# A change to a kernel

A Trainium2 kernel in Tile. Each change is traced through the code before it is run; then its result is given, and at the end why.

## The inputs

From the reference program:

~~~python
D_MODEL = 1024
BATCH = 1
SEQ = 1024
DEPTH = 1
HEAD_DIM = 64
D_A = D_MODEL // 4
D_B = 3 * D_MODEL // 8
D_C = 3 * D_MODEL // 8
D_MIX = D_A + D_B + D_C
N_HEADS_A = D_A // HEAD_DIM
N_BLOCKS_B = D_B // HEAD_DIM
N_HEADS_C = D_C // HEAD_DIM
CHUNK = 128
CONV_B = 4
LRU_C = 8.0
LORA_W = 64
LORA_A = 64
LORA_G = 128
D_FF = 2816
CONV_FF = 3
N_MOD = 6
EPS = 1e-6
LN_EPS = 1e-5
GN_EPS = 64e-5
P_A = 2 * D_A
P_B = 2 * D_B
P_C = 3 * D_C + LORA_W + LORA_A + LORA_G
P_IN = P_A + P_B + P_C
_first_inputs = first_inputs
_narrow_inputs = first_inputs
CHUNK_2 = 64
D_MIX_2 = D_MODEL
S5_WIDTH = D_MIX_2 // 2
S5_GROUP = 16
S5_GROUPS = S5_WIDTH // S5_GROUP
S5_STATE = 64
S5_DT_MIN = 0.001
S5_DT_MAX = 0.1
RET_WIDTH = D_MIX_2 - S5_WIDTH
RET_HEADS = 4
RET_DV = RET_WIDTH // RET_HEADS
RET_DK = RET_DV // 2
D_IN = S5_WIDTH + 2 * RET_HEADS * RET_DK + 2 * RET_WIDTH
CONV_W = 3
ROPE_BASE = 10000.0
DEEPNORM_ALPHA = (2.0 * DEPTH) ** 0.25
DEEPNORM_BETA = (8.0 * DEPTH) ** -0.25
def setup_inputs(seed=0):
    out = dict(first_inputs(seed))
    for name, value in second_inputs(seed + 1).items():
        if name != "x":
            out[name + "_2"] = value
    return out
def setup_inputs(seed=0):
    import zlib
    import numpy as np
    out = dict(_drawn_inputs(seed))
    spreads = {}
    factors = {'rwkv_k_k': 2.694, 's5_lambda_re_2': 3.237, 's5_glu_b_2': 8.0, 's5_out_gain_2': 4.303}
    for name, (base, spread) in spreads.items():
        noise = np.random.default_rng([zlib.crc32(name.encode()), seed]).standard_normal(out[name].shape)
        drawn = base * np.exp(spread * noise) if base else spread * noise
        out[name] = __import__('jax').numpy.asarray(drawn.astype(out[name].dtype))
    for name, factor in factors.items():
        out[name] = (out[name] * factor).astype(out[name].dtype)
    return out
~~~

## The kernel

This version passes the check below. Parts that the changes do not touch are left out, as marked.

~~~python
import math
from contextlib import ExitStack
from itertools import chain
import numpy as np
import concourse.bass as bass
from concourse import mybir
F32 = mybir.dt.float32
F32R = mybir.dt.float32r
AF = mybir.ActivationFunctionType
ALU = mybir.AluOpType
PSUM = bass.MemoryType.PSUM
DRAM = bass.MemoryType.DRAM
P = 128
D = 1024
S = 1024
# ... lines 16 to 22 stand in the diff
DECAY = -math.exp(-0.5)
ALPHA = 2.0 ** 0.25
_PAR = [
    ("c", 8), ("b_mod", 48), ("norm_mix", 8), ("norm_ffn", 8), ("norm_final", 8),
    ("lru_conv_w", 12), ("lru_conv_b", 3), ("lru_b_a", 3), ("lru_b_x", 3), ("lru_lambda", 3),
    ("sgu_ln_g", 2), ("sgu_ln_b", 2), ("rwkv_mu", 11), ("rwkv_w0", 3), ("rwkv_a0", 3),
    ("rwkv_k_k", 3), ("rwkv_k_a", 3), ("rwkv_r_k", 3), ("rwkv_ln_w", 3), ("rwkv_ln_b", 3),
    ("ffn_conv_w", 66), ("ffn_conv_b", 22),
    ("s5_d_2", 4), ("s5_glu_b_2", 4), ("s5_out_gain_2", 4), ("ret_gn_gain_2", 4),
    ("ln1_g_2", 8), ("ln1_b_2", 8), ("ffn_conv_w_2", 66), ("ffn_conv_b_2", 22),
# ... lines 33 to 40 left out
def _constants():
# ... lines 42 to 45 left out
    def put(name, a):
        off[name] = (sum(c.shape[1] for c in cols), a.shape[1])
        cols.append(np.ascontiguousarray(a.astype(f)))
    put("ident", np.eye(P))
    head = (i[:, None] // 64) == (i[None, :] // 64)
    put("ones", np.ones((P, P)))
# ... lines 52 to 59 left out
    blocks = (i[:, None] // 32) == (i[None, :] // 32)
    put("bm", blocks)
# ... lines 62 to 68 left out
    sm = np.ones((P, 64))
    sm[:, 0] = 0.0
    put("scanm", sm)
    put("eps", np.tile(np.array([[EPS, LN_EPS, GN_EPS]]), (P, 1)))
# ... lines 73 to 100 left out
def _down(w):
    out = []
    a = 0
    for gs in GROUPS:
        fw = 1024 // gs
        blk = w[a * P:(a + gs) * P].reshape(gs, P, D // fw, fw).transpose(2, 1, 0, 3)
        out.append(blk.reshape(D // fw, P, 1024))
        a += gs
# ... lines 109 to 112 left out
def layout(inp):
# ... lines 114 to 116 left out
    for n, k in _PAR:
# ... lines 118 to 120 left out
        par.append(a)
# ... lines 122 to 129 left out
    A["w_out"] = _wtiles(np.roll(g["w_out"][0], 384, 0), list(range(8)))
# ... lines 131 to 134 left out
    for n, nm in enumerate(("lru_w_a", "lru_w_x")):
# ... lines 136 to 141 left out
    A["up1"] = _wtiles(g["ffn_w_up"][0], list(range(44)))
    A["down1"] = _down(g["ffn_w_down"][0])
    w = g["w_in_2"][0]
    A["w_in2"] = _wtiles(np.concatenate([w[:, 512:1024], w[:, 1536:], w[:, :512]], 1), list(range(12)))
# ... lines 146 to 149 left out
    st = lambda a, b: np.ascontiguousarray(np.concatenate([a, b], 0))
    lr, li = g["s5_lambda_re_2"][0].T, g["s5_lambda_im_2"][0].T
    dt = np.broadcast_to(g["s5_log_step_2"][0][None, :], (64, 32))
    A["s5lam"] = np.concatenate([st(lr, lr), st(li, li), st(dt, dt)], 1)
    br, bi = (g[n][0].transpose(1, 0, 2).reshape(64, 512) for n in ("s5_b_re_2", "s5_b_im_2"))
    cr, ci = (g[n][0].transpose(2, 0, 1).reshape(64, 512) for n in ("s5_c_re_2", "s5_c_im_2"))
    A["s5b"] = np.concatenate([st(br, bi), st(bi, br)], 1)
    A["s5c"] = np.concatenate([st(cr, ci), st(ci, cr)], 1)
# ... lines 158 to 164 left out
    A["w_out2"] = _wtiles(g["w_out_2"][0], list(range(8)))
    A["up2"] = _wtiles(g["ffn_w_up_2"][0], list(range(44)))
    A["down2"] = _down(g["ffn_w_down_2"][0])
    return A
class K:
    def __init__(self, tc, A, ctx, dbg=None):
        self.tc, self.nc, self.A, self.ctx = tc, tc.nc, A, ctx
        self.dbgs = dbg or {}
        pool = lambda name, bufs=1, **k: ctx.enter_context(tc.tile_pool(name=name, bufs=bufs, **k))
# ... lines 174 to 176 left out
        self.wp = pool("wp", 3)
        self.gp = pool("gp", 5)
# ... lines 179 to 184 left out
        self.con_t = self.cst.tile([P, CONST.shape[1]], F32, name="con")
# ... lines 186 to 191 left out
    def con(self, name):
        o, k = COFF[name]
        return self.con_t[:, o:o + k]
    def small(self, n, name):
        return self.cst.tile([P, n], F32, name=name, tag=name)
    def m2(self, name="m2", w=512, dt=F32):
        return self.mp.tile([P, 528], dt, name=name, tag="m2")[:, 0:w]
# ... lines 199 to 202 left out
    def mt(self, w, name, bufs=2):
        return self.mp.tile([P, w], F32, name=name, tag=name, bufs=bufs)
    def x4(self, n, w=512):
        return self.mp.tile([P, 520], F32, name=f"x4{n}", tag=f"x4{n}", bufs=1)[:, 0:w]
    def ps(self, name="px"):
        return self.px.tile([P, 512], F32, name=name, tag="px")
    def pmm(self, name="pm"):
        return self.pm.tile([P, 512], F32, name=name, tag="pm")
# ... lines 211 to 214 left out
            self.nc.sync.dma_start(self.dbgs[name], ap)
    def load(self, src):
        raw = self.wp.tile([P, 1024], F32, name="wr", tag="wr", bufs=2)
        self.nc.sync.dma_start(raw, src)
        return raw
    def unit(self, src, raw=None):
        nc = self.nc
        raw = self.load(src) if raw is None else raw
        h = self.wp.tile([P, 1024], F32R, name="wh", tag="wh")
        l = self.wp.tile([P, 1024], F32R, name="wl", tag="wl")
# ... lines 225 to 230 stand in the diff
        l = self.ap.tile([P, T], F32R, name="al", tag="a")
        nc.scalar.copy(h, src)
        nc.vector.tensor_sub(l, src, h.bitcast(F32))
        return h, l
    def mm3(self, ps, w, x, start, stop):
        mm = self.nc.tensor.matmul
        mm(ps, w[1], x[0], start=start, stop=False)
        mm(ps, w[0], x[1], start=False, stop=False)
        mm(ps, w[0], x[0], start=False, stop=stop)
    def gemm(self, u, xs, ps=None):
        ps = self.pmm() if ps is None else ps
        n = len(xs)
        for k, x in enumerate(xs):
            sl = slice(k * P, k * P + P)
            self.mm3(ps, (u[0][:, sl], u[1][:, sl]), x, k == 0, k == n - 1)
        return ps
# ... lines 247 to 267 stand in the diff
        nc = self.nc
        acc = self.gp.tile([P, T], F32, name="sq", tag="sq", bufs=1)
        for k, x in enumerate(tiles):
            if k == 0:
                nc.scalar.square(acc, x)
            else:
                t = self.gp.tile([P, T], F32, name="sqt", tag="cv")
                nc.scalar.square(t, x)
                (eng or nc.vector).tensor_add(acc, acc, t)
        return acc
    def norm_mod(self, tiles, G, SH, rb=None):
        out = []
        rb = self.rstd(self.sumsq(tiles), EPS) if rb is None else rb
        nc = self.nc
        for k, x in enumerate(tiles):
            t = self.gp.tile([P, T], F32, name="nt", tag="cv")
            nc.vector.scalar_tensor_tensor(t, x, G[:, k:k + 1], rb, op0=ALU.mult, op1=ALU.mult)
            h = self.ap.tile([P, T], F32R, name="ah", tag="a")
            l = self.ap.tile([P, T], F32R, name="al", tag="a")
            nc.scalar.activation(h, t, AF.Identity, bias=SH[:, k:k + 1])
            nc.vector.scalar_tensor_tensor(l, t, SH[:, k:k + 1], h.bitcast(F32), op0=ALU.add, op1=ALU.subtract)
            out.append((h, l))
        return out
    def norm_slowly(self, tiles):
        nc = self.nc
        rb = self.rstd(self.sumsq(tiles), EPS)
        yield
        for x in tiles:
            nc.gpsimd.tensor_mul(x, x, rb)
            yield
    def mod_slowly(self, tiles, G, SH, out):
        nc = self.nc
        for k, x in enumerate(tiles):
            nc.gpsimd.tensor_scalar(x, x, G[:, k:k + 1], SH[:, k:k + 1], op0=ALU.mult, op1=ALU.add)
            out.append(self.split(x))
            yield
    def mod_init(self):
# ... lines 305 to 307 left out
        self.mod = self.small(48, "mod")
    def mod_chunk(self, m, new, eng):
        nc = self.nc
        for n in range(2):
            acc = self.gp.tile([P, T], F32, name="macc", tag="cv")
            for k in range(KT):
                r = new("wm")
                (nc.scalar if k % 2 and eng is nc.vector else nc.sync).dma_start(r, self.A["w_mod"][k * P:k * P + P, m * 1024 + n * T:m * 1024 + n * T + T])
                c = self.cact[:, k:k + 1]
                if k == 0:
                    eng.tensor_scalar(acc, r, c, None, op0=ALU.mult)
                elif eng is nc.vector:
                    eng.scalar_tensor_tensor(acc, r, c, acc, op0=ALU.mult, op1=ALU.add)
                else:
                    eng.tensor_scalar(r, r, c, None, op0=ALU.mult)
                    eng.tensor_add(acc, acc, r)
                if k % 2:
                    yield
            ps = self.pmm("mod")
            for f in range(4):
                nc.tensor.matmul(ps[:, f:f + 1], acc[:, f * P:f * P + P], self.con("ones")[:, 0:1], start=True, stop=True)
            o = 8 * m + 4 * n
            nc.vector.tensor_add(self.mod[:, o:o + 4], ps[:, 0:4], self.par("b_mod", o, 4))
            yield
    def gain(self, norm, sc, name):
        g = self.small(8, name)
        self.nc.vector.scalar_tensor_tensor(g, self.mod[:, sc * 8:sc * 8 + 8], 1.0, self.par(norm, 0, 8), op0=ALU.add, op1=ALU.mult)
        return g
    def consts1(self):
# ... lines 337 to 340 left out
        self.state = [self.small(64, f"st{j}") for j in range(3)]
        for j in range(3):
            nc.vector.memset(self.state[j], 0.0)
    def consts0(self):
        nc = self.nc
        self.mu1 = self.small(11, "mu1")
        nc.vector.tensor_scalar(self.mu1, self.par("rwkv_mu", 0, 11), -1.0, 1.0, op0=ALU.mult, op1=ALU.add)
        self.ka1 = self.small(3, "ka1")
        nc.vector.tensor_scalar(self.ka1, self.par("rwkv_k_a", 0, 3), -1.0, 1.0, op0=ALU.mult, op1=ALU.add)
# ... lines 350 to 352 left out
        nc.scalar.activation(a, a, AF.Exp, scale=-1.0)
        nc.scalar.activation(a, a, AF.Ln, bias=1.0)
# ... lines 355 to 364 left out
    def conv(self, ps, taps, bias, tail, half, out):
        nc = self.nc
        n = len(taps)
        nc.scalar.activation(out, ps, AF.Identity, bias=bias, scale=taps[0])
        for d in range(1, n):
            nc.vector.scalar_tensor_tensor(out[:, d:], ps[:, :T - d], taps[d], out[:, d:], op0=ALU.mult, op1=ALU.add)
            if half:
                nc.vector.scalar_tensor_tensor(out[:, 0:d], tail[:, n - 1 - d:n - 1], taps[d], out[:, 0:d], op0=ALU.mult, op1=ALU.add)
        if not half:
            nc.scalar.copy(tail, ps[:, T - n + 1:T])
    def w_in(self, half, hs, pre=()):
# ... lines 376 to 379 left out
        for i, tl in enumerate(WIN_C):
            ps = self.gemm(pre[i] if i < len(pre) else self.unit(A["w_in"][i]), hs)
            o = self.gp.tile([P, T], F32, name="pc", tag="cv")
            j = tl - 10
            nc.scalar.activation(o, ps, AF.Copy, scale=self.mu1[:, j:j + 1])
            mu = self.par("rwkv_mu", j)
            nc.vector.scalar_tensor_tensor(o[:, 1:], ps[:, :T - 1], mu, o[:, 1:], op0=ALU.mult, op1=ALU.add)
            if half:
                nc.vector.scalar_tensor_tensor(o[:, 0:1], self.tail_c[:, j:j + 1], mu, o[:, 0:1], op0=ALU.mult, op1=ALU.add)
            else:
                nc.scalar.copy(self.tail_c[:, j:j + 1], ps[:, T - 1:T])
            nc.sync.dma_start(pd[j], o)
            yield
        uv = [self.unit(A["w_inv"][n]) for n in range(2)]
        for b2 in range(2):
            ps = self.pmm()
            for b in range(2):
                sl = slice((2 * b2 + b) * P, (2 * b2 + b + 1) * P)
# ... lines 398 to 405 left out
            v = self.gp.tile([P, T], F32, name="pv", tag="cv")
# ... lines 407 to 409 left out
        for n in range(2):
            ps = self.gemm(self.unit(A["w_in"][11 + n]), hs)
            u = self.gp.tile([P, T], F32, name="pu", tag="cv")
# ... lines 413 to 415 left out
        for n in range(6):
            ps = self.gemm(self.unit(A["w_in"][13 + n]), hs)
            o = self.gp.tile([P, T], F32, name="pb", tag="cv")
# ... lines 419 to 425 left out
    def take(self, half, j, name, new=None):
        t = (new or self.m2)(name)
        self.nc.sync.dma_start(t, self.pd[half][j])
        return t
    def sgu(self, half, put, new):
# ... lines 431 to 436 left out
        ps = self.ps("rsw")
        for q in range(2):
            for h in range(2):
                nc.tensor.matmul(ps[64 * h:64 * h + 64, q * P:q * P + P], self.con("ones")[:, 0:64], w4[:, 2 * q + h, :], start=True, stop=True)
# ... lines 441 to 444 left out
        for b2 in range(2):
            v = self.take(half, 13 + b2, "sv", new)
            vv = v.rearrange("p (b d) -> p b d", b=2)
            for b in range(2):
                st = self.mt(6, "bst")
# ... lines 450 to 512 left out
    def rwkv(self, half, j, put, new):
# ... lines 514 to 516 left out
        ident = self.con("ident")
# ... lines 518 to 521 left out
        ps = self.ps("lo")
        mm(ps, self.lora[0:64, sl], xwa[0:64], start=True, stop=True)
        nc.scalar.activation(sg, ps, AF.Sigmoid, bias=self.par("rwkv_w0", j))
        a = self.m2("a")
        ps = self.ps("lo")
        mm(ps, self.lora[64:128, sl], xwa[64:128], start=True, stop=True)
        nc.scalar.activation(a, ps, AF.Sigmoid, bias=self.par("rwkv_a0", j))
        rn = self.m2("rn")
        nc.scalar.activation(rn, k, AF.Square, scale=self.par("rwkv_k_k", j))
        ps = self.ps("ss")
# ... lines 532 to 552 left out
        nc.scalar.activation(cm, cm, AF.Exp, scale=DECAY)
# ... lines 554 to 569 left out
        nc.scalar.activation(a, a, AF.Identity, scale=self.par("rwkv_k_a", j), bias=self.ka1[:, j:j + 1])
# ... lines 571 to 628 left out
        ps = self.ps("tv")
# ... lines 630 to 636 left out
        ps = self.ps("ta")
# ... lines 638 to 643 left out
        ps = self.ps("xx")
# ... lines 645 to 653 left out
            ps = self.ps("n1")
# ... lines 655 to 673 left out
        F = [self.m2("F") for _ in range(2)]
# ... lines 675 to 677 left out
        bm = lambda n: self.con(n).rearrange("p (q t) -> p q t", q=4).unsqueeze(1).to_broadcast((P, 4, 4, 32))
        ps = self.ps("n3")
# ... lines 680 to 686 left out
        X = self.mt(256, "X", 4)
        Xv = X.rearrange("p (u t) -> p u t", u=8)
        for s in range(2):
            qs = slice(64 * s + 32, 64 * s + 64)
# ... lines 691 to 693 left out
        for u in range(8):
            for s in range(2):
                a0, a1 = slice(64 * s, 64 * s + 32), slice(64 * s + 32, 64 * s + 64)
                mm(pn[a0, 1, u], Xv[a1, u], TTv[a1, 1, u], start=True, stop=True, tile_position=(64 * s + 32, 64 * s))
        for s in range(2):
            a0 = slice(64 * s, 64 * s + 32)
# ... lines 700 to 702 left out
        W = self.m2("W")
        W3 = W.rearrange("p (u k) -> p u k", u=8)
        for h in range(2):
# ... lines 706 to 709 left out
            nc.scalar.copy(W3[:, 4 * h:4 * h + 4], p4[:, :, 0])
            for s in range(2):
                rs = slice(64 * s, 64 * s + 64)
                for n in range(2):
                    nc.vector.tensor_scalar(UV4[n][rs, :, s, 64 * h:64 * h + 64], p4[rs, h2[n], 1], -1.0, None, op0=ALU.mult)
        yield
        MR, pss = [], [self.ps("mr").rearrange("p (c n k) -> p c n k", c=4, n=2) for _ in range(2)]
        for c in range(4):
            for h in range(2):
                hs_ = slice(64 * h, 64 * h + 64)
                for n in range(2):
                    for s in range(2):
                        rs = slice(64 * s, 64 * s + 64)
                        rhs = M[h][s][rs, c, 64 * s:64 * s + 64] if n else BT4[c // 2][rs, c % 2, s, hs_]
                        mm(pss[s][hs_, c, n], W3[rs, 4 * h + c], rhs, start=True, stop=True)
        for s in range(2):
            m = new("MR").rearrange("p (c n k) -> p c n k", c=4, n=2)
            nc.vector.tensor_sub(m[:, :, 0], self.con("id64").unsqueeze(1).to_broadcast((P, 4, 64)), pss[s][:, :, 0])
            for n in range(2):
                nc.vector.tensor_sub(m[:, h2[n], 1], A4[n][:, :, 3 * s], pss[s][:, h2[n], 1])
            MR.append(m)
# ... lines 731 to 734 left out
        for ch in range(CH):
            c, s = ch // 2, 1 - ch % 2
            ps = self.ps("sc")
            for h in range(2):
                hs_ = slice(64 * h, 64 * h + 64)
# ... lines 740 to 745 left out
        ps = self.ps("oo")
        for ch in range(CH):
            c, s = ch // 2, 1 - ch % 2
            for h in range(2):
                hs_ = slice(64 * h, 64 * h + 64)
# ... lines 751 to 754 left out
        nc.scalar.copy(y, ps)
        t = self.m2("yt")
        nc.scalar.square(t, ps)
        pv = self.ps("gn")
        mm(pv, self.con("hones"), t, start=True, stop=True)
        nc.scalar.activation(t, pv, AF.Sqrt, scale=1.0 / 64, bias=self.eps(GN_EPS))
        nc.vector.reciprocal(t, t)
        nc.vector.tensor_mul(y, y, t)
        nc.scalar.activation(y, y, AF.Identity, scale=self.par("rwkv_ln_w", j), bias=self.par("rwkv_ln_b", j))
# ... lines 764 to 769 left out
    def scan_mask(self):
        if not hasattr(self, "scm"):
            self.scm = self.small(512, "scm")
            self.nc.gpsimd.tensor_copy(self.scm.rearrange("p (c t) -> p c t", c=8),
                                       self.con("scanm").unsqueeze(1).to_broadcast((P, 8, 64)))
        return self.scm
    def mix1(self, half, late=None):
# ... lines 777 to 779 left out
        new = self.m2 if half else self.a2
        rest = chain(self.sgu(half, put, new), self.lru(half, put, new))
        pair = lambda j, new: self.rwkv(half, j, put, new)
        if half:
            yield from chain(pair(0, new), pair(1, new), pair(2, new), rest)
        else:
# ... lines 786 to 788 left out
            while act:
                if n == LATE:
                    act.append(pair(1, self.a2))
                for g in list(act):
                    if next(g, "end") == "end":
                        act.remove(g)
                        if todo:
                            act.append(todo.pop(0))
# ... lines 797 to 809 left out
    def acts(self, name):
        out = []
        for t, here in self.out[name]:
            if not here:
                src = t
                t = self.gp.tile([P, T], F32, name="ya", tag="cv")
                self.nc.sync.dma_start(t, src)
            out.append(self.split(t))
        return out
    def w_out1(self, half, ys, xs):
        nc = self.nc
        for f in range(8):
            ps = self.gemm(self.unit(self.A["w_out"][f]), ys)
            x = self.xp.tile([P, T], F32, name="x", tag="x")
            nc.sync.dma_start(x, self.A["xT"][f, :, half * T:half * T + T])
            nc.vector.scalar_tensor_tensor(x, ps, self.mod[:, 16 + f:17 + f], x, op0=ALU.mult, op1=ALU.add)
            xs.append(x)
            yield
    def ffn(self, blk, half, hs, acc, last=None):
        nc, A = self.nc, self.A
        sfx = "" if blk == 1 else "_2"
        up, down = A[f"up{blk}"], A[f"down{blk}"]
        tails = self.tails.setdefault(blk, self.small(44, f"ft{blk}"))
# ... lines 833 to 858 stand in the diff
                n = first + i
                ps = self.gemm(self.unit(up[n]), hs)
                cv = self.gp.tile([P, T], F32, name="cv", tag="cv")
                taps = [self.par("ffn_conv_w" + sfx, 22 * (2 - d) + n) for d in range(3)]
                self.conv(ps, taps, self.par("ffn_conv_b" + sfx, n), tails[:, 2 * n:2 * n + 2], half, cv)
                nc.scalar.activation(cv, cv, AF.Silu)
                cvs.append(cv)
                yield
            gt = []
            for i in range(gs):
                n = first + i
                ps = self.gemm(self.unit(up[22 + n]), hs)
# ... lines 871 to 876 stand in the diff
            first += gs
# ... lines 878 to 897 stand in the diff
        NG = 32
        self.Ed, self.Fd = (self.dram([8, P, 512], n) for n in ("s5E", "s5F"))
        self.Gd = self.dram([P, 4096], "s5G")
        self.tab = self.dram([4, 2, P, 520], "s5t")
        sgn = self.con("sign")
        q = {}
        def sm(name):
            q[name] = self.cst.tile([P, NG], F32, name="s5" + name, tag="s5" + name)
            return q[name]
        lam = self.m2("s5lam", 96)
        nc.sync.dma_start(lam, A["s5lam"])
        lr, li, ls = (lam[:, 32 * n:32 * n + 32] for n in range(3))
        ar, th, mag, kq, sn, sh, cs = (sm(n) for n in ("ar", "th", "mag", "kq", "sn", "sh", "cs"))
        t0, t1 = sm("t0"), sm("t1")
# ... lines 912 to 915 left out
        self.rho = rho = sm("rho")
        nc.scalar.activation(rho, ar, AF.Exp, scale=8.0)
        big = 12582912.0
        nc.vector.tensor_scalar(kq, th, 1.0 / (2 * math.pi), big, op0=ALU.mult, op1=ALU.add)
# ... lines 920 to 923 left out
        for cc in (c1, c2, c3):
            nc.vector.scalar_tensor_tensor(th, kq, -cc, th, op0=ALU.mult, op1=ALU.add)
        nc.scalar.activation(sn, th, AF.Sin)
        nc.scalar.activation(sh, th, AF.Sin, scale=0.5)
        mul(cs, sh, sh)
        nc.vector.tensor_scalar(cs, cs, -2.0, 1.0, op0=ALU.mult, op1=ALU.add)
        br, bi = sm("br"), sm("bi")
        mul(br, mag, cs)
        mul(bi, mag, sn)
        wr, wi, dn = sm("wr"), sm("wi"), sm("dn")
        mul(dn, lr, lr)
        mul(t0, li, li)
        add(dn, dn, t0)
        nc.vector.reciprocal(dn, dn)
# ... lines 938 to 940 left out
        add(wr, wr, t1)
# ... lines 942 to 956 left out
        for k in range(1, 8):
# ... lines 958 to 962 left out
            add(PI[:, :, k], PI[:, :, k], t0)
# ... lines 964 to 981 left out
        for n, t in enumerate((pw, rv, W1, W2, C1, C2)):
# ... lines 983 to 985 left out
    def s5_tables(self):
        nc = self.nc
        t0, t1, cs, sn = self.s5t
        sgn = self.con("sign")
        gmul, gadd, gsub = nc.gpsimd.tensor_mul, nc.gpsimd.tensor_add, nc.gpsimd.tensor_sub
        for _ in range(3):
            gmul(t0, cs, cs)
            gmul(t1, sn, sn)
            gmul(sn, sn, cs)
            gsub(cs, t0, t1)
            nc.gpsimd.tensor_scalar(sn, sn, 2.0, None, op0=ALU.mult)
        for b in range(4):
            gs = slice(8 * b, 8 * b + 8)
            Ct, St = (self.m2("s5tab", 520) for _ in range(2))
            C3, S3 = (t.rearrange("p (g n) -> p g n", g=8) for t in (Ct, St))
            nc.gpsimd.memset(C3[:, :, 0], 1.0)
            nc.gpsimd.memset(S3[:, :, 0], 0.0)
            nc.gpsimd.tensor_copy(C3[:, :, 1], cs[:, gs])
            nc.gpsimd.tensor_copy(S3[:, :, 1], sn[:, gs])
            tq = self.m2("s5tq", 256).rearrange("p (g n) -> p g n", g=8)
            m = 1
            while m < 64:
                cm, sm_ = (t[:, :, m:m + 1].to_broadcast((P, 8, m)) for t in (C3, S3))
                lo, hi = slice(1, m + 1), slice(m + 1, 2 * m + 1)
                gmul(C3[:, :, hi], C3[:, :, lo], cm)
                gmul(tq[:, :, 0:m], S3[:, :, lo], sm_)
                gmul(S3[:, :, hi], S3[:, :, lo], cm)
                gsub(C3[:, :, hi], C3[:, :, hi], tq[:, :, 0:m])
                gmul(tq[:, :, 0:m], C3[:, :, lo], sm_)
                gadd(S3[:, :, hi], S3[:, :, hi], tq[:, :, 0:m])
                m *= 2
            nc.gpsimd.tensor_scalar(St, St, sgn, -1.0, op0=ALU.mult, op1=ALU.mult)
            for n, t in enumerate((Ct, St)):
                nc.gpsimd.dma_start(self.tab[b, n], t)
            yield
    def s5_mats(self):
        nc, A = self.nc, self.A
        gmul, gadd, gsub = nc.gpsimd.tensor_mul, nc.gpsimd.tensor_add, nc.gpsimd.tensor_sub
        mul, add = nc.vector.tensor_mul, nc.vector.tensor_add
# ... lines 1025 to 1027 left out
        ts = []
        for n in range(6):
            t = self.m2("s5m", 528 if n == 2 else 512)
            nc.sync.dma_start(t[:, 0:512], self.s5m[n])
            ts.append(t)
        nc.gpsimd.memset(ts[2][:, 512:528], 0.0)
        (PR, PI), (QR, QI) = p3(ts[0]), p3(ts[1])
        W1p = ts[2]
        W1, W2, C1, C2 = (gc(t) for t in ts[2:])
# ... lines 1037 to 1042 left out
        def make(b):
            gs = slice(4 * b, 4 * b + 4)
            wb = lambda t: t[:, gs].unsqueeze(2).to_broadcast(sh4)
            pb = lambda t: t[:, gs].unsqueeze(3).to_broadcast(sh4)
            E, tmp = self.m2("s5E"), self.m2("s5tmp")
            mul(v4(E), wb(W1), pb(QR))
            mul(v4(tmp), wb(W2), pb(QI))
            add(E, E, tmp)
            F, tmp = self.m2("s5F"), self.m2("s5tmp")
            gmul(v4(F), wb(C1), pb(PR))
            gmul(v4(tmp), wb(C2), pb(PI))
# ... lines 1054 to 1065 left out
                nc.tensor.transpose(ps[:, g * P:g * P + P], E[:, g * P:g * P + P], self.con("ident"))
# ... lines 1067 to 1119 left out
                nc.tensor.transpose(pt[:, i * P:i * P + P], o[:, i * P:i * P + P], self.con("ident"))
# ... lines 1121 to 1149 left out
    def s5(self, half, put):
        nc = self.nc
        mul, add, sub = nc.vector.tensor_mul, nc.vector.tensor_add, nc.vector.tensor_sub
        ys = []
        for b in range(4):
            ld = lambda src, name: (lambda t: (nc.sync.dma_start(t, src), t)[1])(self.m2(name))
            E, F = ([ld(src[2 * b + n], name) for n in range(2)] for src, name in ((self.Ed, "E"), (self.Fd, "F")))
            G = [ld(self.Gd[:, (2 * b + n) * 512:(2 * b + n + 1) * 512], "G") for n in range(2)]
# ... lines 1158 to 1209 left out
            for i in range(4):
                nc.tensor.transpose(ps[:, i * P:i * P + P], yt[:, i * P:i * P + P], self.con("ident"))
            yf = self.x4(b)
            for i in range(2):
                nc.scalar.copy(yf[:, i * 256:i * 256 + 256].rearrange("p (n h l) -> p l h n", n=32, h=4),
                               ps[:, i * 256:i * 256 + 256].rearrange("p (l h n) -> p l h n", l=2, h=4))
            ys.append(yf)
            yield
        sp = []
        for y in ys:
            h, l = self.m2("s5yh", 512, F32R), self.m2("s5yl", 512, F32R)
            nc.scalar.copy(h, y)
            sub(l, y, h.bitcast(F32))
            sp.append((h, l))
        sq = None
        for f2 in range(2):
            u = self.unit(self.A["glu"][f2])
            for f in range(2):
                n = 2 * f2 + f
                ps = self.ps("glu")
                for k in range(4):
                    sl = slice((4 * f + k) * P, (4 * f + k + 1) * P)
                    self.mm3(ps, (u[0][:, sl], u[1][:, sl]), sp[k], k == 0, k == 3)
                z = self.gp.tile([P, T], F32, name="glz", tag="cv")
                nc.scalar.activation(z, ps, AF.Sigmoid, bias=self.par("s5_glu_b_2", n))
                mul(ys[n], ys[n], z)
            yield
        rb = self.rstd(self.sumsq(ys), LN_EPS, 512.0)
        for n in range(4):
            nc.vector.scalar_tensor_tensor(ys[n], ys[n], self.par("s5_out_gain_2", n), rb, op0=ALU.mult, op1=ALU.mult)
            put(n, ys[n])
        yield
    def ret(self, half, put):
        nc = self.nc
        mul, add, sub = nc.vector.tensor_mul, nc.vector.tensor_add, nc.vector.tensor_sub
        mm = nc.tensor.matmul
        pd = self.qd[half]
        ld = lambda src, name: (lambda t: (nc.sync.dma_start(t, src), t)[1])(self.m2(name))
# ... lines 1248 to 1255 left out
        for n in range(4):
# ... lines 1257 to 1261 left out
            add(a1, a1, a2)
            qk.append(a1)
# ... lines 1264 to 1266 left out
        qx = [self.m2("qx") for _ in range(2)]
        for n in range(2):
            mul(v4(qx[n]), v4(q[n]), b4(xi[:, n]))
        kt = [self.m2("kt") for _ in range(2)]
        for n in range(2):
            ps = self.ps("rk")
            for b in range(4):
                nc.tensor.transpose(ps[:, b * P:b * P + P], k[n][:, b * P:b * P + P], self.con("ident"))
# ... lines 1275 to 1277 left out
        for b in range(4):
            v = ld(pd[4 + b], "rv")
            v3 = v.rearrange("p (h e) -> p h e", h=4)
            m = self.mt(4, "rvm")
            nc.vector.reduce_sum(m, v3, axis=mybir.AxisListType.X)
            nc.vector.scalar_tensor_tensor(v3, m.unsqueeze(2).to_broadcast((P, 4, P)), -1.0 / P, v3, op0=ALU.mult, op1=ALU.add)
            vs.append(v)
        RS = [t for _ in range(2) for t in (lambda m: (m[:, 0], m[:, 1]))(self.m2("RS").rearrange("p (b n e) -> p b n e", b=2, n=2))]
        carry = self.retR.rearrange("p (n e) -> p n e", n=2)
        nc.gpsimd.tensor_copy(RS[0], carry)
        for b in range(4):
            ps = self.ps("rr")[:, 0:256].rearrange("p (n e) -> p n e", n=2)
            for n in range(2):
                for h in range(2):
                    hs, hd = slice(64 * h, 64 * h + 64), 2 * n + h
                    mm(ps[hs, n], kt[n][:, b * P + 64 * h:b * P + 64 * h + 64], vs[b][:, hd * P:hd * P + P], start=True, stop=True)
            dst = RS[b + 1] if b < 3 else carry
            for n in range(2):
                nc.vector.scalar_tensor_tensor(dst[:, n], RS[b][:, n], rc[:, 512 + n:513 + n], ps[:, n], op0=ALU.mult, op1=ALU.add)
        yield
        for h in range(4):
            hs, n = slice(64 * (h % 2), 64 * (h % 2) + 64), h // 2
            ps = self.ps("rs")
            for b in range(4):
                bs = slice(b * P, b * P + P)
                mm(ps[:, bs], k[n][hs, bs], q[n][hs, bs], start=True, stop=True)
            sm = self.m2("rsm")
            mul(v4(sm), v4(ps), b4(mask[:, h]))
            ps = self.ps("ro")
            for b in range(4):
                bs = slice(b * P, b * P + P)
                mm(ps[:, bs], vs[b][:, h * P:h * P + P], sm[:, bs], start=True, stop=False)
                mm(ps[:, bs], RS[b][hs, n], qx[n][hs, bs], start=False, stop=True)
            t = self.m2("rq")
            nc.scalar.square(t, ps)
            pv = self.ps("rv")
            mm(pv, self.con("ones"), t, start=True, stop=True)
            nc.scalar.activation(t, pv, AF.Sqrt, scale=1.0 / P, bias=self.eps(LN_EPS))
            nc.vector.reciprocal(t, t)
            nc.vector.scalar_tensor_tensor(t, ps, self.par("ret_gn_gain_2", h), t, op0=ALU.mult, op1=ALU.mult)
            gt = ld(pd[8 + h], "gt")
            mul(t, t, gt)
            put(4 + h, t, h == 3)
            yield
    def mix2(self, half):
        put = self.puts(f"z{half}")
        yield from self.s5(half, put)
        yield from self.ret(half, put)
    def norm_final(self, half, xs, out):
        nc = self.nc
        xd = self.dram([8, P, T], f"xn{half}")
        self.xn = getattr(self, "xn", {})
        self.xn[half] = xd
        rb = self.rstd(self.sumsq(xs), EPS)
        yield
        for k, x in enumerate(xs):
            t = self.gp.tile([P, T], F32, name="nt", tag="cv")
            nc.vector.scalar_tensor_tensor(t, x, self.par("norm_final", k), rb, op0=ALU.mult, op1=ALU.mult)
            nc.sync.dma_start(xd[k], t)
            out.append(self.split(t))
            yield
    def w_out2(self, half, ys, xs):
        nc = self.nc
        for f in range(8):
            ps = self.gemm(self.unit(self.A["w_out2"][f]), ys)
            if half:
                x = self.m2("x2")
            else:
                x = self.xp.tile([P, T], F32, name="x", tag="x")
            nc.sync.dma_start(x, self.xn[half][f])
            nc.vector.scalar_tensor_tensor(x, x, ALPHA, ps, op0=ALU.mult, op1=ALU.add)
            xs.append(x)
            yield
    def layer_norm(self, xs, g, b):
        nc = self.nc
        acc = self.gp.tile([P, T], F32, name="sm", tag="sq", bufs=1)
        nc.vector.tensor_add(acc, xs[0], xs[1])
        for x in xs[2:]:
            nc.vector.tensor_add(acc, acc, x)
        ps = self.ps("mu")
        nc.tensor.matmul(ps, self.con("ones"), acc, start=True, stop=True)
        for x in xs:
            nc.vector.scalar_tensor_tensor(x, ps, -1.0 / 1024, x, op0=ALU.mult, op1=ALU.add)
        rb = self.rstd(self.sumsq(xs), LN_EPS)
# ... lines 1362 to 1402 stand in the diff
                nc.gpsimd.tensor_mul(x, x, rb)
                nc.scalar.activation(x, x, AF.Identity, scale=self.par(g, k), bias=self.par(b, k))
            nc.sync.dma_start(out[k * P:k * P + P, T + ts.start:T + ts.stop], x)
def weave(main, fill, ratio, steps=None):
    acc = 0.0
    n = 0
    while steps is None or n < steps:
        if next(main, "end") == "end":
            return
        n += 1
        acc += ratio
        while acc >= 1.0:
            acc -= 1.0
            next(fill, "end")
def weaver(*gr):
    acc = [0.0] * (len(gr) // 2)
    while True:
        for n in range(len(acc)):
            acc[n] += gr[2 * n + 1]
            while acc[n] >= 1.0:
                acc[n] -= 1.0
                next(gr[2 * n], None)
        yield
def run(g):
    for _ in g:
        pass
def body(tc, A, out, dbg=None, upto=99):
    with ExitStack() as ctx:
# ... lines 1431 to 1435 left out
        first = k.mod_chunk(1, k.a2, nc.vector)
        weave(first, iter(()), 0, 5)
        x0 = xload(0)
        run(first)
        rb = k.rstd(k.sumsq(x0), EPS)
        for x in x0[N0:]:
            nc.gpsimd.tensor_mul(x, x, rb)
        k.consts0()
        G1 = k.gain("norm_mix", 1, "G1")
        first = k.mod_chunk(0, k.a2, nc.vector)
        weave(first, iter(()), 0, 5)
        pre = [k.load(A["w_in"][n]) for n in range(2)]
        run(first)
        pre = [k.unit(None, pre[0]), pre[1]]
        h0 = k.norm_mod(x0[:N0], G1, k.mod[:, 0:8], rb)
        run(k.mod_slowly(x0[N0:], G1[:, N0:], k.mod[:, N0:8], h0))
        wa = k.w_in(0, h0, [pre[0], k.unit(None, pre[1])])
        weave(wa, iter(()), 0, 3)
        k.consts1()
        k.consts2()
        prep = k.s5_prep()
        mods = chain(*(k.mod_chunk(m, k.x2, nc.gpsimd) for m in (2, 4, 3, 5)))
# ... lines 1458 to 1467 stand in the diff
        run(mods)
        k.dbg("mod", k.mod)
        xa, xb = [], []
        fill = chain(k.mix1(1), k.s5_mats())
# ... lines 1472 to 1499 stand in the diff
        run(main)
        h = [k.split(x) for x in yb]
        main = k.ffn(2, 1, h, yb, lambda ts: k.layer_norm_end(yb, "ln2_g_2", "ln2_b_2", ts, out))
        weave(main, iter(()), 0, 8)
        k.layer_norm(ya, "ln2_g_2", "ln2_b_2")
        for n in range(8):
# ... lines 1506 to 1512 stand in the diff
R2 = 1.3
# ... lines 1514 to 1519 stand in the diff
    from concourse import mybir as _mybir
    from concourse.bass_utils import run_bass_kernel_spmd as _run
    nc = _bacc.Bacc("TRN2", target_bir_lowering=False, num_devices=1)
    arrays, A = {}, {}
    for name, a in layout(inputs).items():
        arrays[f"in_{name}_dram"] = a
        A[name] = nc.dram_tensor(f"in_{name}_dram", a.shape, _mybir.dt.from_np(a.dtype), kind="ExternalInput").ap()
    out = nc.dram_tensor("out_0_dram", (D, S), _mybir.dt.float32, kind="ExternalOutput").ap()
    with _tile.TileContext(nc) as tc:
        body(tc, A, out)
    r = _run(nc, [arrays], core_ids=[0])
    return np.ascontiguousarray(r.results[0]["out_0_dram"].T)[None]
~~~

## The check

Each version is built for the chip and then run in the instruction-level simulator with its race detector on. The run must end, and the outputs must be finite and agree with the reference within bounds. A version can fail by a data race, a semaphore race, a deadlock, NaN or inf, wrong values, a read of memory that it has not written, or a refusal by the build. The simulator fills memory that was never written with NaN and refuses most reads of bytes that still belong to an earlier tile. Tile gives a tile its slot at its first write; tiles of one tag take their slots in the order in which the code first writes them, while other ready work may be reordered; a deadlock over slots is found when the kernel is built.

## Change 1, to the kernel above

~~~diff
--- before.py
+++ after.py
@@ -16,7 +16,7 @@
 T = 512
 KT = 8
 FF = 22
-GROUPS = [4, 4, 4, 4, 4, 2]
+GROUPS = [4, 4, 4, 4, 2, 4]
 EPS = 1e-6
 LN_EPS = 1e-5
 GN_EPS = 64e-5
@@ -225,6 +225,15 @@
         nc.scalar.copy(h, raw)
         nc.vector.tensor_sub(l, raw, h.bitcast(F32))
         return h, l
+    def unit2(self, src):
+        nc = self.nc
+        raw = self.load(src)
+        h, l = ([self.m2("u2", T, F32R) for _ in range(2)] for _ in range(2))
+        for n in range(2):
+            r = raw[:, n * T:n * T + T]
+            nc.scalar.copy(h[n], r)
+            nc.vector.tensor_sub(l[n], r, h[n].bitcast(F32))
+        return h, l
     def split(self, src):
         nc = self.nc
         h = self.ap.tile([P, T], F32R, name="ah", tag="a")
@@ -247,21 +256,20 @@
     def eps(self, eps):
         n = (EPS, LN_EPS, GN_EPS).index(eps)
         return self.con("eps")[:, n:n + 1]
-    def rstd(self, sq, eps, n=1024.0, blocks=4):
+    def rstd(self, sq, eps, n=1024.0, eng=None):
         nc = self.nc
         ps = self.ps("st")
-        for b in range(blocks):
+        for b in range(4):
             nc.tensor.matmul(ps[:, b:b + 1], sq[:, b * P:b * P + P], self.con("ones")[:, 0:1], start=True, stop=True)
         r = self.mt(4, "rs")
-        nc.scalar.activation(r[:, 0:blocks], ps[:, 0:blocks], AF.Sqrt, scale=1.0 / n, bias=self.eps(eps))
-        nc.vector.reciprocal(r[:, 0:blocks], r[:, 0:blocks])
-        W = blocks * P
-        dg = self.gp.tile([P, T], F32, name="dg", tag="cv")[:, 0:W]
-        for b in range(blocks):
-            nc.vector.tensor_scalar(dg[:, b * P:b * P + P], self.con("ident"), r[:, b:b + 1], None, op0=ALU.mult)
-        pb = self.ps("rb")[:, 0:W]
+        nc.scalar.activation(r, ps[:, 0:4], AF.Sqrt, scale=1.0 / n, bias=self.eps(eps))
+        nc.vector.reciprocal(r, r)
+        dg = self.gp.tile([P, T], F32, name="dg", tag="cv")
+        for b in range(4):
+            (eng or nc.vector).tensor_scalar(dg[:, b * P:b * P + P], self.con("ident"), r[:, b:b + 1], None, op0=ALU.mult)
+        pb = self.ps("rb")
         nc.tensor.matmul(pb, self.con("ones"), dg, start=True, stop=True)
-        rb = self.gp.tile([P, T], F32, name="rb", tag="rb", bufs=1)[:, 0:W]
+        rb = self.gp.tile([P, T], F32, name="rb", tag="rb", bufs=1)
         nc.scalar.copy(rb, pb)
         return rb
     def sumsq(self, tiles, eng=None):
@@ -833,26 +841,32 @@
         first = 0
         un = 0
         pend = None
-        def down_group(grp):
+        def down_group(grp, ts=slice(0, T), us=None):
             nonlocal un
             n0, gs, gt = grp
             per = 8 // gs
             for uu in range(gs):
-                u = self.unit(down[un])
-                un += 1
+                u = us[uu] if us else self.unit(down[un + uu])
                 for q in range(per):
                     f = uu * per + q
-                    ps = self.pmm()
+                    ps = self.pmm()[:, ts]
                     for k in range(gs):
                         o = k * per * P + q * P
-                        self.mm3(ps, (u[0][:, o:o + P], u[1][:, o:o + P]), gt[k], k == 0, k == gs - 1)
+                        w = [t[o // T][:, o % T:o % T + P] if isinstance(t, list) else t[:, o:o + P] for t in u]
+                        self.mm3(ps, w, [t[:, ts] for t in gt[k]], k == 0, k == gs - 1)
+                    x = acc[f][:, ts]
                     if blk == 1:
-                        nc.vector.scalar_tensor_tensor(acc[f], ps, self.mod[:, 40 + f:41 + f], acc[f], op0=ALU.mult, op1=ALU.add)
+                        nc.vector.scalar_tensor_tensor(x, ps, self.mod[:, 40 + f:41 + f], x, op0=ALU.mult, op1=ALU.add)
                     elif n0 == 0:
-                        nc.vector.scalar_tensor_tensor(acc[f], acc[f], ALPHA, ps, op0=ALU.mult, op1=ALU.add)
+                        nc.vector.scalar_tensor_tensor(x, x, ALPHA, ps, op0=ALU.mult, op1=ALU.add)
                     else:
-                        nc.vector.tensor_add(acc[f], acc[f], ps)
-                yield
+                        nc.vector.tensor_add(x, x, ps)
+                    if us:
+                        yield
+                if not us:
+                    yield
+            if not us:
+                un += gs
         for gs in GROUPS:
             cvs = []
             for i in range(gs):
@@ -871,6 +885,8 @@
                 nc.vector.tensor_mul(cvs[i], cvs[i], ps)
                 gt.append(self.split(cvs[i]))
                 yield
+            if last and first + gs == FF:
+                us = [self.unit2(down[un + pend[1] + n]) for n in range(2)]
             if pend is not None:
                 yield from down_group(pend)
             pend = (first, gs, gt)
@@ -878,20 +894,19 @@
         if last is None:
             yield from down_group(pend)
             return
-        _, gs, gt = pend
-        us = [self.unit(down[un + uu]) for uu in range(gs)]
-        per = 8 // gs
-        for n in range(2):
-            ts = slice(n * T // 2, n * T // 2 + T // 2)
-            for f in range(8):
-                u = us[f // per]
-                ps = self.pmm()[:, 0:T // 2]
-                for k in range(gs):
-                    o = k * per * P + (f % per) * P
-                    self.mm3(ps, (u[0][:, o:o + P], u[1][:, o:o + P]), [t[:, ts] for t in gt[k]], k == 0, k == gs - 1)
-                nc.vector.tensor_add(acc[f][:, ts], acc[f][:, ts], ps)
-            last(ts)
-            yield
+        us += [self.unit(down[un + uu]) for uu in range(2, gs)]
+        halves = [slice(0, T // 2), slice(T // 2, T)]
+        ends = [last(ts) for ts in halves]
+        for n, ts in enumerate(halves):
+            for _ in down_group(pend, ts, us):
+                next(ends[n])
+                if n:
+                    next(ends[0])
+                yield
+        for _ in range(self.LN_STEPS):
+            next(ends[1])
+        run(ends[0])
+        run(ends[1])
     def s5_prep(self):
         nc, A = self.nc, self.A
         mul, add, sub = nc.vector.tensor_mul, nc.vector.tensor_add, nc.vector.tensor_sub
@@ -1362,41 +1377,56 @@
         for k, x in enumerate(xs):
             nc.vector.scalar_tensor_tensor(x, x, self.par(g, k), rb, op0=ALU.mult, op1=ALU.mult)
             nc.scalar.activation(x, x, AF.Identity, bias=self.par(b, k))
+    LN_STEPS = 7
     def layer_norm_end(self, xs, g, b, ts, out):
         nc = self.nc
         W = T // 2
         xs = [x[:, ts] for x in xs]
-        V, G = nc.vector, nc.gpsimd
-        def total(ts):
-            acc = []
-            for eng, part in ((V, ts[:NV]), (G, ts[NV:])):
-                if len(part) > 1:
-                    a = self.m2("sum", W)
-                    eng.tensor_add(a, part[0], part[1])
-                    for t in part[2:]:
-                        eng.tensor_add(a, a, t)
-                    acc.append(a)
-                else:
-                    acc += part
-            if len(acc) > 1:
-                V.tensor_add(acc[0], acc[0], acc[1])
-            return acc[0]
+        acc = self.m2("sm", W)
+        for k in range(8):
+            if k == 1:
+                nc.gpsimd.tensor_add(acc, xs[0], xs[1])
+            elif 1 < k < 7:
+                nc.gpsimd.tensor_add(acc, acc, xs[k])
+            yield
+        yield
         ps = self.ps("mu")[:, 0:W]
-        nc.tensor.matmul(ps, self.con("ones"), total(xs), start=True, stop=True)
-        m = self.m2("m", W)
-        nc.scalar.activation(m, ps, AF.Copy, scale=-1.0 / 1024)
-        sq = []
+        for n, x in enumerate((acc, xs[7])):
+            nc.tensor.matmul(ps, self.con("ones"), x, start=n == 0, stop=n == 1)
+        sums = [None, None]
         for k, x in enumerate(xs):
-            if k < NV:
-                V.scalar_tensor_tensor(x, ps, -1.0 / 1024, x, op0=ALU.mult, op1=ALU.add)
+            nc.vector.scalar_tensor_tensor(x, ps, -1.0 / 1024, x, op0=ALU.mult, op1=ALU.add)
+            sq = self.m2("sqt", W)
+            nc.scalar.square(sq, x)
+            n = k % 3 == 1
+            if sums[n] is None:
+                sums[n] = sq
             else:
-                G.tensor_add(x, x, m)
-            sq.append(self.m2("sqt", W))
-            nc.scalar.square(sq[k], x)
-        acc = total(sq)
-        rb = self.rstd(acc, LN_EPS, blocks=2)
+                (nc.vector, nc.gpsimd)[n].tensor_add(sums[n], sums[n], sq)
+            if k % 3 == 2:
+                yield
+        yield
+        yield
+        yield
+        st = self.ps("st")
+        for c in range(2):
+            for n in range(2):
+                nc.tensor.matmul(st[:, c:c + 1], sums[n][:, c * P:c * P + P], self.con("ones")[:, 0:1], start=n == 0, stop=n == 1)
+        r = self.mt(4, "rs")[:, 0:2]
+        nc.scalar.activation(r, st[:, 0:2], AF.Sqrt, scale=1.0 / 1024, bias=self.eps(LN_EPS))
+        nc.vector.reciprocal(r, r)
+        dg = self.m2("dg", W)
+        for c in range(2):
+            nc.vector.tensor_scalar(dg[:, c * P:c * P + P], self.con("ident"), r[:, c:c + 1], None, op0=ALU.mult)
+        yield
+        rb = self.ps("rb")[:, 0:W]
+        nc.tensor.matmul(rb, self.con("ones"), dg, start=True, stop=True)
+        t = self.m2("rb", W)
+        nc.scalar.copy(t, rb)
+        rb = t
+        yield
         for k, x in enumerate(xs):
-            if k < NV:
+            if k % 4 < 3:
                 nc.vector.scalar_tensor_tensor(x, x, self.par(g, k), rb, op0=ALU.mult, op1=ALU.mult)
                 nc.scalar.activation(x, x, AF.Identity, bias=self.par(b, k))
             else:
@@ -1458,10 +1488,10 @@
         h1 = []
         x1 = xload(1)
         n1 = chain(k.norm_slowly(x1), k.mod_slowly(x1, G1, k.mod[:, 0:8], h1))
-        weave(wa, weaver(prep, 1.0, n1, 1.2), 1, 8)
+        weave(wa, weaver(prep, R6, n1, R12), 1, N6)
         run(prep)
         fill = k.mix1(0)
-        weave(wa, weaver(fill, R0, n1, 1.0, mods, R2), 1)
+        weave(wa, weaver(fill, R0, n1, R13, mods, R2), 1)
         run(n1)
         weave(k.w_in(1, h1), weaver(fill, R1, mods, R2), 1)
         run(fill)
@@ -1472,28 +1502,29 @@
         weave(k.w_out1(0, k.acts("y0"), xa), fill, R3)
         G2 = k.gain("norm_ffn", 4, "G2")
         h = k.norm_mod(xa, G2, k.mod[:, 24:32])
-        weave(k.ffn(1, 0, h, xa), weaver(fill, R4, k.s5_tables(), 0.1), 1)
+        weave(k.ffn(1, 0, h, xa), weaver(fill, R4, k.s5_tables(), R8), 1)
         h2a = []
-        weave(k.w_out1(1, k.acts("y1"), xb), weaver(k.norm_final(0, xa, h2a), 1.6, fill, R5), 1)
+        weave(k.w_out1(1, k.acts("y1"), xb), weaver(k.norm_final(0, xa, h2a), R9, fill, R5), 1)
         for n in range(8):
             k.dbg(f"x2_{n}", xa[n])
         h = k.norm_mod(xb, G2, k.mod[:, 24:32])
         weave(k.w_in2(0, h2a), fill, R5)
         run(fill)
-        weave(k.ffn(1, 1, h, xb), k.mix2(0), 0.32)
+        weave(k.ffn(1, 1, h, xb), k.mix2(0), R10)
         ya = []
-        run(k.w_out2(0, k.acts("z0"), ya))
+        h2b = []
+        fill = k.norm_final(1, xb, h2b)
+        weave(k.w_out2(0, k.acts("z0"), ya), fill, R7)
         for n in range(8):
             k.dbg(f"z0_{n}", k.out["z0"][n][0])
-        h2b = []
-        run(k.norm_final(1, xb, h2b))
+        run(fill)
         k.layer_norm(ya, "ln1_g_2", "ln1_b_2")
         for n in range(8):
             k.dbg(f"x3_{n}", ya[n])
         run(k.w_in2(1, h2b))
         h = [k.split(x) for x in ya]
         main = k.ffn(2, 0, h, ya)
-        weave(main, k.mix2(1), 0.36, 66 - 6)
+        weave(main, k.mix2(1), R11, N11)
         yb = []
         run(k.w_out2(1, k.acts("z1"), yb))
         k.layer_norm(yb, "ln1_g_2", "ln1_b_2")
@@ -1506,7 +1537,6 @@
             nc.sync.dma_start(out[n * P:n * P + P, 0:T], ya[n])
         run(main)
 N0 = 3
-NV = 5
 LATE = 10
 R0 = 2.4
 R1 = 2.0
@@ -1514,6 +1544,16 @@
 R3 = 1.0
 R4 = 0.9
 R5 = 1.0
+R7 = 2.0
+R8 = 0.1
+R9 = 1.6
+R10 = 0.32
+R11 = 0.36
+N11 = 60
+R12 = 1.2
+R13 = 1.0
+N6 = 8
+R6 = 1.0
 def kernel(**inputs):
     import concourse.bacc as _bacc
     import concourse.tile as _tile
~~~

### Trace

1. Hunks in order.
 - `GROUPS` becomes `[4,4,4,4,2,4]`; it feeds both `_down` and `ffn`.
 - `unit2`: a split weight unit held in four `m2` tiles of 512 columns, F32R.
 - `rstd`: `blocks` goes and an unused `eng` arrives; tags `cv`, `rb`, `rs`, `px`.
 - `down_group`: column range `ts`, preloaded units `us`, new `un` accounting.
 - `ffn`: prefetch of two units by `unit2`; the tail is now two passes with two generators.
 - `layer_norm_end`: now a generator, tags `m2`, `px`, `rs`.
 - `body`: ratios get names, and `norm_final(1)` is woven into `w_out2(0)`.
 - Constants: `NV` goes; R6 to R13, N6, N11 arrive.

2. GROUPS and weights. The sum is 22. For the 2-group, `_down` has `fw = 512`, giving 2 units of [P, 2·512]; for a 4-group, `fw = 256` and 4 units. Units total 22. In `down_group` with gs=2, per=4, offset `k*512 + q*128`, f = uu*4+q: this matches the layout. With gs=4, offset `k*256 + q*128`, f = uu*2+q: matches. Layout and reader share one list, so the order stays consistent.

3. Unit index. Does moving `un` break it? Groups 0 to 3 are done at un=16 when the last gate loop ends (first=18, 18+4==FF). `pend` is (16,2,…), so `us` reads `down[16+2+n]` = 18, 19. Then `down_group(pend)` with `us=None` reads 16, 17 and sets un=18. Finally `range(2, gs)` reads 20, 21. All are the right units.

4. `w` slicing. For a `unit2` entry, `u` is a pair of lists; the largest o is 3·256+128 = 896, giving `t[1][:, 384:512]`, in bounds. No 128-column piece straddles 512, since 512 is a multiple of 128. For a `unit` entry it is `t[:, o:o+P]`. The order [h, l] suits `mm3`, which uses `w[1]` as the low part. F32R `m2` with `.bitcast(F32)` on the slice also appears in `s5`; the tile width of 528 is unchanged for the tag.

5. Slots of `m2`: is there a deadlock? `yb` for half 1 is eight `m2("x2")` tiles, live to the end. `us` adds 8: 16. The bufs line is left out, but the old `layer_norm_end` bounds it: eight `yb`, eight `sqt` (all written before `total(sq)` runs), and one `sum` needed before any of them can be released. That is 17 at once, and that version builds, so bufs is at least 17. The new code needs 16 plus `sm` of half 0 = 17. Next in order is `sm` of half 1, first written from xs[0] and xs[1] of that half, which exist only once f=0 and f=1 of pass 2 are done. Those are the last uses of `us[0]`, whose four tiles then return. Pass 2's matmuls need only `pmm` and existing tiles, not `m2`. The three `sqt` of the first batch fit in the remaining freed slots, plus `sm` of half 0 after its `mu` matmul. The wait chain has no cycle.

6. `wr`, `wh`, `wl`. Two `raw` slots serve four loads in turn: 18, 19, then 16, 17. Blocked `unit2` copies would hold `raw`, but step 5 shows 16 slots suffice. Units 20 and 21 hold two of three `wh`/`wl` slots, and nothing asks for another after them.

7. Generator steps. Pass 1: `down_group` with `us` yields 8 times (4 units × 2). `next(ends[0])` after f=k runs iteration k: k=0 nothing, k=1 adds xs[0]+xs[1], k=2..6 add xs[k], k=7 nothing. Each xs[k] is updated before it is read. Yields in the generator: 8, 1, then two in the loop (k=2, 5), three, one after `dg`, one after `rb` = 16. `ends[0]` gets 8+8 = 16 nexts, so no StopIteration is raised; `ends[1]` gets 8+7 = 15. The two `run` calls finish both. The tenth next of `ends[0]`, which starts to centre half 0, comes in pass 2 after all of pass 1; it writes columns 0:256 while pass 2 uses 256:512.

8. Arithmetic of `layer_norm_end`. `acc` sums xs[0..6], xs[7] enters by the second matmul with start false, stop true: all eight. `n = k % 3 == 1`: k=1,4,7 go to `sums[1]`, and 0,2,3,5,6 to `sums[0]`. Both are non-None before `st`. For column c, n=0 starts and n=1 accumulates; then c=1's start clears the bank's bits, but column 0 is already complete. The Trainium skill's PSUM page says a `first_mm` clears bits and not data, so column 0 survives. `dg` is two blocks, `rb` broadcasts, and it is copied to SBUF.

9. Operand legality. GpSimd takes `acc`, `xs`, `sums[1]`, and in the last loop `x, rb` where `rb = t` is SBUF. PSUM `ps` goes only to the Vector engine with one SBUF tensor. ScalarE copies `rb` from PSUM. All legal by the PSUM page's access table.

10. PSUM `px` order: mu0, st0, rb0, then mu1, st1, rb1. The last `next(ends[0])` of pass 2 copies rb0 out before mu1 is traced. At most one is needed at a time, and `pss` in `rwkv` already holds two.

11. `rstd`. Remaining callers pass no `blocks`; with 4 blocks the new text is the old one. `layer_norm_end` no longer calls it. Its `rs` tile keeps width 4.

12. Woven `norm_final(1)`. `weave(..., R7)` gives up to 16 nexts for 9 yields; `run(fill)` closes the rest, so `h2b` has 8 entries before `w_in2(1, h2b)`. `self.xn[0]` was set earlier and is not overwritten by `xn[1]`. Could tag `a` or `x` block? The `acts("z0")` splits come first; `h2b` splits may wait for their release, which comes from `w_out2` matmuls that take neither `a` nor `cv` tiles. `ya` and `xb` are 16 tiles of the tag `x`, as when `w_out2` preceded `norm_final`; a `ya` tile that finds no free slot waits for the last reads of an `xb` tile in `norm_final(1)`, which reads no `ya`. No cycle.

13. `N11 = 60`. Steps total 3·22 = 66. After the last gate loop remain 2 (pending pair) + 4 = 6, so the stop lands after the gates as before. Held `gt` tiles: 4+8 = 12, formerly 8+4. Other constants repeat the old numbers, and no reference to `NV` remains in the printed lines.

14. Weighing. Nothing found fails. The riskiest new access is the `unit2` tiles in `m2` beside `yb`; the old simultaneous need of 17 slots together with the release of `us[0]` by f=0 and f=1 closes it. The forecast is a pass, the remaining doubt lying in left-out pool sizes.

Verdict before the run: it passes the check (chance of passing: 87 in 100).

### Result

The version passed the check.

## Why change 1 passed

A near version deadlocked:

~~~text
DeadlockException: Deadlock detected!
Tile wh_21166 (needed by I-21168, InstTensorCopy from kernel.py::225) is waiting for a slot of tag 'wh' (without tag= or offset=, a tile's tag is its name) of pool 'wp' (bufs=3); all of that tag's slots are held by wh_21148, wh_21154, wh_21160.
If the tiles on a line above must be live at the same time, raise bufs= for their tag or give some of them another tag.
  line 1542, in kernel: with _tile.TileContext(nc) as tc:
~~~

From that version to this one (the hunks that bear on the fault; 10 others are left out):

~~~diff
--- before.py
+++ after.py
@@ -226,4 +226,13 @@
         nc.vector.tensor_sub(l, raw, h.bitcast(F32))
         return h, l
+    def unit2(self, src):
+        nc = self.nc
+        raw = self.load(src)
+        h, l = ([self.m2("u2", T, F32R) for _ in range(2)] for _ in range(2))
+        for n in range(2):
+            r = raw[:, n * T:n * T + T]
+            nc.scalar.copy(h[n], r)
+            nc.vector.tensor_sub(l[n], r, h[n].bitcast(F32))
+        return h, l
     def split(self, src):
         nc = self.nc
@@ -844,5 +853,6 @@
                     for k in range(gs):
                         o = k * per * P + q * P
-                        self.mm3(ps, (u[0][:, o:o + P], u[1][:, o:o + P]), [t[:, ts] for t in gt[k]], k == 0, k == gs - 1)
+                        w = [t[o // T][:, o % T:o % T + P] if isinstance(t, list) else t[:, o:o + P] for t in u]
+                        self.mm3(ps, w, [t[:, ts] for t in gt[k]], k == 0, k == gs - 1)
                     x = acc[f][:, ts]
                     if blk == 1:
@@ -876,4 +886,6 @@
                 gt.append(self.split(cvs[i]))
                 yield
+            if last and first + gs == FF:
+                us = [self.unit2(down[un + pend[1] + n]) for n in range(2)]
             if pend is not None:
                 yield from down_group(pend)
@@ -883,16 +895,17 @@
             yield from down_group(pend)
             return
-        us = [self.unit(down[un + uu]) for uu in range(gs)]
+        us += [self.unit(down[un + uu]) for uu in range(2, gs)]
         halves = [slice(0, T // 2), slice(T // 2, T)]
-        end = iter(())
-        for ts in halves:
-            new = last(ts)
+        ends = [last(ts) for ts in halves]
+        for n, ts in enumerate(halves):
             for _ in down_group(pend, ts, us):
-                next(new)
-                next(end, None)
+                next(ends[n])
+                if n:
+                    next(ends[0])
                 yield
-            run(end)
-            end = new
-        run(end)
+        for _ in range(self.LN_STEPS):
+            next(ends[1])
+        run(ends[0])
+        run(ends[1])
     def s5_prep(self):
         nc, A = self.nc, self.A
~~~

The riskiest place is the final down group. `GROUPS` now ends in 4, and the two column halves each walk all four weight units, so no unit is released until the second half has used it.

The near version built them all with `us = [self.unit(down[un + uu]) for uu in range(gs)]`. Each `unit` writes one `wh` and one `wl`, and the message gives tag `wh` bufs=3. The first three units fill it. The fourth waits at line 225, likely `nc.scalar.copy(h, raw)` in `unit`, for a slot that only the second half frees, and that half comes after the first, which needs unit four. The message lists one waiter, `wh_21166`, and three holders, `wh_21148`, `wh_21154`, `wh_21160`.

Here `us = [self.unit2(down[un + pend[1] + n]) for n in range(2)]` puts two units in eight `m2` tiles, and `us += [self.unit(down[un + uu]) for uu in range(2, gs)]` leaves two in `wh`: two of three slots. The `isinstance(t, list)` line reads either form.

The rule comes from the message: tiles live at the same time may not exceed the bufs of their tag. The original's last group of 2 needed two units, which fitted.

On a chip. No chip run of this version is shown, and a pass in the simulator leaves that open.

The trace in hindsight. The forecast was right. Step 6 decided it ("Units 20 and 21 hold two of three `wh`/`wl` slots"), with step 5 for the `m2` cost of the move. Step 5's 8 + 8 + 1 = 17 recounts on both sides, and step 7's 16 yields and 15 nexts hold.

Step 13 is false in "Other constants repeat the old numbers": `R7 = 2.0` repeats none, since `w_out2(0)` and `norm_final(1)` were run one after the other; step 12 does treat it as new.

Steps 5 and 12 rested on left-out pool sizes, step 5 through a lower bound; the pass settles that `m2`, `a`, `cv` and `x` suffice at build.

To carry over. When a change makes two passes over the same weight units, count the units live until the second pass against the bufs of their tag; if some move to another pool, count that pool's live tiles as well.
